# A change to a kernel

A Trainium2 kernel in raw Bass. Each change is traced through the code before it is run; then its result is given, and at the end why.

## The inputs

From the reference program:

~~~python
D_MODEL = 1024
BATCH = 1
SEQ = 512
DEPTH = 2
D_CONV = D_MODEL
CONV_WIDTH = 3
RET_HEADS = 4
RET_QK_DIM = 128
RET_V_DIM = 256
RET_QK = RET_HEADS * RET_QK_DIM
RET_V = RET_HEADS * RET_V_DIM
CHUNK = 128
ROPE_BASE = 10000.0
D_FF = 4 * D_MODEL
EPS = 1e-6
MAX_START = 1024
IN_SIZES = (D_CONV, D_CONV, D_CONV, RET_QK, RET_QK, RET_V, RET_V, D_MODEL, D_MODEL)
D_IN = 3 * D_CONV + 2 * RET_QK + 2 * RET_V + 2 * D_MODEL
DEPTH_2 = 1
GRID_W = 64
CTX_LEN = 256
N_MIXERS = 2
N_MOD = 6
NORM_EPS = 1e-6
NA_HEADS = 16
NA_HEAD_DIM = D_MODEL // NA_HEADS
NA_WIN_H = 8
NA_WIN_W = 16
HY_FILTER_WIDTH = 64
HY_EMB_DIM = 33
HY_BANDS = (HY_EMB_DIM - 1) // 2
HY_SHORT_WIDTH = 3
HY_DECAY_TARGET = 1e-2
HY_SHORT_DECAY_PCT = 0.3
HY_LONG_DECAY_PCT = 1.5
D_FF_2 = 2816
FFN_CONV_WIDTH = 3
_drawn_inputs = setup_inputs
def setup_inputs(seed=0):
    out = dict(first_inputs(seed))
    for name, value in second_inputs(seed + 1).items():
        if name != "x":
            out[name + "_2"] = value
    return out
def setup_inputs(seed=0):
    import zlib
    import numpy as np
    out = dict(_drawn_inputs(seed))
    spreads = {}
    factors = {'ret_norm': 6.576,
     'norm_final': 2.727,
     'l0_norm1_2': 7.842,
     'l0_na_q_gain_2': 8.0,
     'l0_na_k_gain_2': 8.0,
     'l0_na_rpb_2': 8.0,
     'l0_ffn_conv_b_2': 31.567,
     'l0_norm2_2': 8.0}
    for name, (base, spread) in spreads.items():
        noise = np.random.default_rng([zlib.crc32(name.encode()), seed]).standard_normal(out[name].shape)
        drawn = base * np.exp(spread * noise) if base else spread * noise
        out[name] = __import__('jax').numpy.asarray(drawn.astype(out[name].dtype))
    for name, factor in factors.items():
        out[name] = (out[name] * factor).astype(out[name].dtype)
    return out
~~~

## The kernel

This version passes the check below. Parts that the changes do not touch are left out, as marked.

~~~python
from contextlib import ExitStack
import numpy as np
import concourse.bass as bass
from concourse import mybir
F32 = mybir.dt.float32
F32R = mybir.dt.float32r
I32 = mybir.dt.int32
ACT = mybir.ActivationFunctionType
ALU = mybir.AluOpType
AX_X = mybir.AxisListType.X
P = 128
D = 1024
DT = D // P
S = 512
# ... lines 15 to 64 left out
CTX = 256
GRID_W, GRID_H = 64, S // 64
NH, HD = 16, 64
WIN = 16
CT = CTX // P
TILES = NH // 2
STEPS = TOK
KEYS = 256
# ... lines 73 to 76 left out
MASKS = sum(REAL_KEYS)
# ... lines 78 to 85 left out
V_STARTS = [0, 64, 192, 320, 384]
# ... lines 87 to 97 left out
ATT_JOBS = 3 * TILES
# ... lines 99 to 129 left out
def build(nc, x, ctx_in, weights, mod_weights, params, positions, decay, key_mask, rpb, block_ones, ident, out):
    ROUNDS = weights.shape[0] // RING
    X_PARTS, X_PART = DT // 2, 2
    LATE = 3
    ctx = ExitStack()
    with ctx:
        sem = lambda name: ctx.enter_context(nc.semaphore(name))
        KB = 1024
        base = -(-nc.sbuf_base // 64) * 64
        def at(name, offset, shape, dt=F32):
            return nc.alloc_sbuf_tensor_at(name, [P, *shape], dt, offset=base + offset)
# ... lines 141 to 143 left out
        X = at("X", 0, [DT, S])
# ... lines 145 to 167 left out
        turns = at("turns", 128 * KB, [2, S])
        E = at("E", 104 * KB, [4, S])
        ROOT, SUMSQ = 2, 3
        SQUARES = (2, 0)
        ctx_acc = at("ctx_acc", 106 * KB, [MOD_CTX, P])
        mod_w = at("mod_w", 80 * KB, [MOD_GROUP, BLK])
        ST = at("ST", 112 * KB, [3, 2, S], F32R)
        st_tmp = at("st_tmp", 124 * KB, [2, S])
        V_hi = at("V_hi", 80 * KB, [TOK, RH * RV], F32R)
        V_lo = at("V_lo", 96 * KB, [TOK, RH * RV], F32R)
        z_pos = at("z_pos", 124 * KB, [S], I32)
        z = at("z", 48 * KB, [2, S + 4])
        HC_hi = at("HC_hi", 48 * KB, [DT, CTX], F32R)
        HC_lo = at("HC_lo", 56 * KB, [DT, CTX], F32R)
        HC_lo_f = at("HC_lo_f", 56 * KB, [DT, CTX])
        ctx_sb = at("ctx_sb", 64 * KB, [DT, CTX])
        both_gains = at("both_gains", 211 * KB + 64, [2 * DT])
        weigh_roots = at("weigh_roots", 211 * KB + 128, [DT])
        eps_sq = at("eps_sq", 211 * KB + 192, [1])
        SUM1, SQUARES1 = 2, (0, 1)
        q_hi = at("q_hi", 96 * KB, [2, S], F32R)
        q_lo = at("q_lo", 100 * KB, [2, S], F32R)
        q_lo_f = at("q_lo_f", 100 * KB, [2, S])
        k_hi = at("k_hi", 104 * KB, [2 * HEAD_KEYS + S - CTX], F32R)
        k_lo = at("k_lo", 110 * KB, [2 * HEAD_KEYS + S - CTX], F32R)
        k_lo_f = at("k_lo_f", 110 * KB, [2 * HEAD_KEYS + S - CTX])
        v_sb = at("v_sb", 116 * KB, [2, 7, P])
        prob = at("prob", 123 * KB, [2, S])
        pt = at("pt", 127 * KB, [2, 4, 2, P])
        toeplitz = at("toeplitz", 135 * KB, [2, REACH])
        mask_sb = at("mask_sb", 137 * KB, [MASKS])
        block_sb = at("block_sb", 137 * KB + 4 * MASKS, [P])
        ident_sb = at("ident_sb", 137 * KB + 4 * (MASKS + P), [P])
        sq_q = at("sq_q", 137 * KB + 4 * (MASKS + 2 * P), [S])
# ... lines 202 to 207 stand in the diff
        ctx_sum = at("ctx_sum", 218 * KB, [CTX])
        ctx_root = at("ctx_root", 219 * KB, [CTX])
        gated = at("gated", 112 * KB, [2, S + 2])
        conv = at("conv", 120 * KB, [2, S])
        gains = at("gains", 204 * KB + 4 * PARAMS + 512 + 8 * MOD_TILES + 128, [3 * DT + 8])
        stat = at("stat", 204 * KB + 4 * PARAMS + 512 + 8 * MOD_TILES + 256, [12])
        MIN, SUM, INV, IDLE = 0, 2, 4, 6
        CTX_BANK, SUM_BANK, SCORE_BANKS, TURN_BANK, OUT_BANK = 2, 3, (4, 5), 6, 7
        ps = ctx.enter_context(nc.psum_tensor("ps", [P, 8, 512], F32))
        NORM_BANK, MOD_BANK, TOKEN_BANK = 4, 5, 6
        RET_BANKS, VAR_BANK = (4, 5, 1), 0
        O_BANKS = (2, 6)
        EARLY_BANKS = (0, 6)
        w_loaded = [sem(f"w_loaded{q}") for q in range(RING)]
        w_hi_ready = sem("w_hi_ready")
        w_lo_ready = sem("w_lo_ready")
        jobs_done = sem("jobs_done")
        bank_free = sem("bank_free")
        tiles_ready = sem("tiles_ready")
        ev_ready = sem("ev_ready")
        ss_ready = sem("ss_ready")
        ms_ready = sem("ms_ready")
        rt_ready = sem("rt_ready")
        h_scaled = sem("h_scaled")
        h_high = sem("h_high")
        sc_ready = sem("sc_ready")
        st_ready = sem("st_ready")
        pv_done = sem("pv_done")
        o_copied = sem("o_copied")
        var_ready = sem("var_ready")
        squares_added = sem("squares_added")
        dev_ready = sem("dev_ready")
        x_loaded = [sem(f"x_loaded{j}") for j in range(X_PARTS)]
        x_squared = sem("x_squared")
        sq_done = sem("sq_done")
        mod_read = sem("mod_read")
        both_ready = sem("both_ready")
        weights_ready = sem("weights_ready")
        sq1_done = sem("sq1_done")
        u_ready = sem("u_ready")
        ss1_ready = sem("ss1_ready")
        last_squared = sem("last_squared")
        ms1_ready = sem("ms1_ready")
        rt1_ready = sem("rt1_ready")
        ctx_loaded = sem("ctx_loaded")
        ctx_squared = sem("ctx_squared")
        par_loaded = sem("par_loaded")
        decay_loaded = sem("decay_loaded")
        angles_ready = sem("angles_ready")
        sines_ready = sem("sines_ready")
        cond_sig = sem("cond_sig")
        mod_loaded = sem("mod_loaded")
        mod_summed = sem("mod_summed")
        mod_used = sem("mod_used")
        late_loaded = sem("late_loaded")
        toep_loaded = [sem("toep_loaded0"), sem("toep_loaded1")]
        ctx_ss_ready = sem("ctx_ss_ready")
        ctx_ms_ready = sem("ctx_ms_ready")
        ctx_rt_ready = sem("ctx_rt_ready")
        hc_scaled = sem("hc_scaled")
        hc_high = sem("hc_high")
        hc_ready = sem("hc_ready")
        ctx_mm = sem("ctx_mm")
        sq_ready = {kind: sem(f"sq_{kind}_ready") for kind in ("kc", "k", "q")}
        raw_copied = {kind: sem(f"raw_{kind}_copied") for kind in ("kc", "k", "q")}
        sum_ready = {kind: sem(f"sum_{kind}_ready") for kind in ("kc", "k", "q")}
        root_ready = {kind: sem(f"root_{kind}_ready") for kind in ("kc", "k", "q")}
        item_ready = {kind: sem(f"item_{kind}_ready") for kind in ("kc", "k", "q")}
        vt_ready = sem("vt_ready")
# ... lines 277 to 282 stand in the diff
        exp_ready = sem("exp_ready")
        inv_ready = sem("inv_ready")
        prob_ready = sem("prob_ready")
        turned = sem("turned")
        pt_ready = sem("pt_ready")
        weighed = sem("weighed")
        o_split = sem("o_split")
        conv_ready = sem("conv_ready")
        out_stored = sem("out_stored")
        by_group = mod[:, :].rearrange("p (g s w) -> p g s w", s=MOD_GROUP, w=2)
        def vector(which, m=0, who=0):
            if who:
                return mod_ctx[:, (which * DT + m) * 2:(which * DT + m) * 2 + 1]
            at_tile = MOD_ORDER.index(which * DT + m)
            return mod[:, at_tile * 2:at_tile * 2 + 1]
        def all_of(which, who=0):
            if who:
                return mod_ctx[:, 2 * which * DT:2 * (which + 1) * DT].rearrange(
                    "p (g s w) -> p g s w", s=MOD_CTX, w=2)[:, :, :, 0]
            if which < 2:
                g = which * DT // MOD_CTX
                return by_group[:, g:g + DT // MOD_CTX, 0:MOD_CTX, 0]
            first = MOD_ORDER.index(which * DT)
            return mod[:, 2 * first:2 * (first + DT)].rearrange("p (g s w) -> p g s w", s=MOD_CTX, w=2)[:, :, :, 0]
        def by_column(ap):
            return ap.rearrange("p (r c) -> p c r", c=GRID_W)
        def g_kept(m):
            return early[:, m, :] if m < EARLY_G else Cf[:, m, :]
        def in_columns(ap):
            return ap.rearrange("p (c r) -> p c r", r=GRID_H)
        def job_of(T, kind):
            return ATT_JOB + 3 * T + ("k", "q", "v").index(kind)
        def ctx_values(T):
            return ps[:, CTX_BANK, CTX:2 * CTX] if T else ps[:, OUT_BANK, 0:CTX]
        def ctx_sums(T):
# ... lines 318 to 325 left out
        def _(sp):
# ... lines 327 to 345 left out
            for T in range(TILES):
# ... lines 347 to 359 left out
        def _(pool):
            def low(n, q, hi=None, lo=None):
# ... lines 362 to 364 left out
                for c in range(0, BLK, LOW_COLS):
                    last = nc.gpsimd.tensor_tensor(lo[:, c:c + LOW_COLS], w_raw[:, q, c:c + LOW_COLS],
                                                   hi[:, c:c + LOW_COLS].bitcast(F32), ALU.subtract)
                last.then_inc(w_lo_ready, 1)
            def low_rounds(first, last):
                with pool.Fori(first, last) as i:
                    for q in range(RING):
                        low(i * RING + q, q)
            for L in range(DEPTH):
                core = L * LAYER_JOBS + JOB_G + EARLY_G + RING - 1
                low_rounds(L * LAYER_JOBS // RING, core // RING)
                for n in range(core // RING * RING, core):
                    low(n, n % RING)
                for h in range(RH):
                    pool.wait_ge(o_copied, L * RH + (h + 1))
                    nc.gpsimd.tensor_tensor(Alf[:, h, :], Alf[:, h, :], Alf[:, RH + h, :],
                                            ALU.add).then_inc(squares_added, 1)
                for n in range(core, core // RING * RING + RING):
                    low(n, n % RING)
                low_rounds(core // RING + 1, (L + 1) * LAYER_JOBS // RING)
            def head_biases(head):
                if head < 2:
                    pool.wait_ge(bias_cleared, 1)
                pool.wait_ge(toep_loaded[head % 2], (head // 2 + 1) * 16)
                if head >= BIAS_SLOTS:
                    T, a = divmod(head - BIAS_SLOTS, 2)
                    pool.wait_ge(min_ready, 2 * STEPS * T + 2 * (STEPS - 1) + a + 1)
                for kind in range(3):
                    n = REAL_KEYS[kind]
                    o = (head % BIAS_SLOTS) * BIAS_LEN + kind * KEYS + REAL[kind].start
                    t = TOEPLITZ_OFF[kind]
                    last = nc.gpsimd.tensor_tensor(
                        bias[:, o:o + n], mask_sb[:, MASK_OFF[kind]:MASK_OFF[kind] + n],
                        toeplitz[:, head % 2, t:t + n], ALU.subtract)
                last.then_inc(bias_ready, 1)
# ... lines 400 to 412 stand in the diff
                low(WO_JOB + RING + q, q)
            low_rounds(WO_ROUND + 2, ROUNDS)
        @block.tensor
        def _(pe):
            def product(dst, w, xs, start, stop):
                for a, (l, r) in enumerate(((0, 0), (0, 1), (1, 0))):
                    mm = nc.tensor.matmul(dst, w[l], xs[r], start=start and a == 0, stop=stop and a == 2)
                return mm
            def job(n, q, hi, lo, tiles, kt=DT, bank=None):
                pe.wait_ge(w_lo_ready, n + 1)
                pe.wait_ge(bank_free, n + 1)
                for k in range(kt):
                    if tiles is not None:
                        pe.wait_ge(tiles_ready, tiles + (k + 1))
                    mm = product(ps[:, q if bank is None else bank, :], (w_hi[:, q, k * P:(k + 1) * P], w_lo[:, q, k * P:(k + 1) * P]),
                                 (hi[:, k, :], lo[:, k, :]), k == 0, k == kt - 1)
                mm.then_inc(jobs_done, 1)
            def jobs(n0, count, hi, lo, tiles, kt=DT):
                with pe.Fori(0, count // RING) as i:
                    for q in range(RING):
                        job(n0 + i * RING + q, q, hi, lo, tiles, kt)
            def norm_sum(v, by_token=False):
                pe.wait_ge(ss_ready, v + 1)
                if by_token:
                    for t in range(TOK):
                        nc.tensor.matmul(ps[:, TOKEN_BANK, 2 * t:2 * t + 2], E[:, SUMSQ, t * P:(t + 1) * P],
                                         ones[:, 0:2], start=True, stop=True)
                nc.tensor.matmul(ps[:, NORM_BANK, :], ones[:, :], E[:, SUMSQ, :], start=True,
                                 stop=True).then_inc(ms_ready, 1)
            def value_jobs(L, n0, tiles):
                pe.wait_ge(bank_free, n0 + RING)
                for i in range(V_JOBS // RING):
                    if i == 1:
                        pe.wait_ge(rt_ready, 2 * L + 1)
# ... lines 447 to 511 left out
            pe.sem_inc(jobs_done, RING)
            pe.sem_inc(bank_free, RING)
            pe.sem_inc(mod_used, 1)
# ... lines 515 to 566 left out
            def dense(T, kind, first, last):
                n = job_of(T, kind)
                if first == 0:
                    pe.wait_ge(w_lo_ready, n + 1)
                    if kind == "k" and T:
                        pe.wait_ge(sq_ready["q"], T)
                    if kind == "q" and T:
                        pe.wait_ge(vt_ready, 2 * T)
                    if kind == "v":
                        pe.wait_ge(sq_ready["k"], T + 1)
                for k in range(first, last):
                    if T == 0 and kind == "k":
                        pe.wait_ge(tiles_ready, ATT_TILE + (k + 1))
                    mm = product(ps[:, n % 2, :], weight_tiles(n, k), (H_hi[:, k, :], H_lo[:, k, :]),
                                 k == 0, k == DT - 1)
                if last == DT:
                    mm.then_inc(jobs_done, 1)
            def dense_ctx(T, kind):
                n = job_of(T, kind)
                pe.wait_ge(w_lo_ready, n + 1)
                if kind == "k":
                    pe.wait_ge(sq_ready["kc"], T)
                    if T > 1:
                        pe.wait_ge(vt_ready, 2 * T)
                    if T == 0:
                        pe.wait_ge(bank_free, ATT_JOB - 1 + RING)
                elif T:
                    pe.wait_ge(root_ready["kc"], T + 1)
                dst = ctx_values(T) if kind == "v" else ps[:, CTX_BANK, 0:CTX]
                for k in range(DT):
                    if T == 0 and kind == "k":
                        pe.wait_ge(hc_ready, k + 1)
                    mm = product(dst, weight_tiles(n, k), (HC_hi[:, k, :], HC_lo[:, k, :]), k == 0, k == DT - 1)
                mm.then_inc(ctx_mm, 1)
            def head_sums(T, kind):
                pe.wait_ge(sq_ready[kind], T + 1)
                if kind == "kc":
                    dst, src = ctx_sums(T), sq_kc
                    pe.wait_ge(vt_ready, 2 * T)
                elif kind == "k":
                    dst, src = ps[:, SUM_BANK, :], sq_k
                    pe.wait_ge(v_ready, 2 * T)
                    if T == 0:
                        pe.wait_ge(root_ready["kc"], 1)
# ... lines 611 to 617 stand in the diff
                    pe.wait_ge(root_ready["q"], T + 1)
                else:
                    pe.wait_ge(v_ready, 2 * T + 1)
                for c, tile in enumerate(range(4) if part == 0 else range(4, 7)):
                    if tile < len(V_STARTS):
                        src = vt[:, V_STARTS[tile]:V_STARTS[tile] + P]
                    else:
                        src = vt_ctx[:, (tile - 5) * P:(tile - 4) * P]
                    mm = nc.tensor.transpose(ps[:, SUM_BANK, c * P:(c + 1) * P], src, ident_sb[:, :])
                mm.then_inc(v_mm, 1)
            def scores(g):
                T, i = divmod(g, STEPS)
                if i == 0:
                    for kind in ("k", "q", "kc"):
                        pe.wait_ge(item_ready[kind], T + 1)
                if g:
                    pe.wait_ge(min_ready, 2 * g)
                step = S - KEY0[i]
                first = (T % 2) * HEAD_KEYS + KEY0[i]
                for a, (l, r) in enumerate(((0, 0), (0, 1), (1, 0))):
                    for head in range(2):
                        rows = slice(HD * head, HD * head + HD)
                        mm = nc.tensor.matmul(
                            ps[:, SCORE_BANKS[head], :], (q_hi, q_lo)[l][rows, T % 2, i * P:(i + 1) * P],
                            (k_hi, k_lo)[r][rows, first:first + 2 * step].rearrange("p (a n) -> p a n", n=step)[:, :, 0:KEYS],
                            start=a == 0, stop=a == 2)
                        if a == 2:
                            mm.then_inc(s_ready, 1)
            def turn(g, head):
                pe.wait_ge(prob_ready, 2 * g + head + 1)
                if 2 * g + head:
                    pe.wait_ge(pt_ready, 2 * g + head)
                for c, at_col in enumerate(CHUNK_COLS[g % STEPS]):
                    mm = nc.tensor.transpose(ps[:, TURN_BANK, c * P:(c + 1) * P], prob[:, head, at_col:at_col + P],
                                             ident_sb[:, :])
# ... lines 653 to 671 left out
            def output(m, first, last):
                if first == 0:
                    pe.wait_ge(w_lo_ready, WO_JOB + m + 1)
                    if m == 0:
                        pe.wait_ge(sq_ready["q"], TILES)
                    else:
                        pe.wait_ge(vt_ready, 2 * TILES)
                    if m == 3:
                        pe.wait_ge(v_ready, 2 * TILES)
                for k in range(first, last):
                    pe.wait_ge(o_split, k + 1)
                    mm = product(ps[:, m, :], weight_tiles(WO_JOB + m, k), (B_hi[:, k, :], A_lo[:, k, :]),
                                 k == 0, k == DT - 1)
                if last == DT:
                    mm.then_inc(jobs_done, 1)
            def split_sum(v, last, count):
                pe.wait_ge(ss_ready, v + 1)
                nc.tensor.matmul(ps[:, NORM_BANK, :], ones[:, :], E[:, SUMSQ, :], start=True, stop=False)
                pe.wait_ge(last, count)
                nc.tensor.matmul(ps[:, NORM_BANK, :], ones[:, :], E[:, 0, :], start=False,
                                 stop=True).then_inc(ms_ready, 1)
            dense_ctx(0, "k")
            pe.wait_ge(ctx_rt_ready, 1)
            split_sum(2 * DEPTH, sq_done, 2 * DEPTH * DT)
            pe.wait_ge(ss1_ready, 1)
            nc.tensor.matmul(ps[:, TOKEN_BANK, :], ones[:, :], early[:, SUM1, :], start=True,
                             stop=True).then_inc(ms1_ready, 1)
            pe.wait_ge(late_loaded, 16 * LATE)
            dense_ctx(0, "v")
            head_sums(0, "kc")
            dense_ctx(1, "k")
            for k in range(DT):
                dense(0, "k", k, k + 1)
                dense(0, "q", k, k + 1)
            head_sums(0, "k")
            dense(0, "v", 0, DT)
            head_sums(0, "q")
            dense(1, "k", 0, DT)
            turn_values(0, 0)
            dense(1, "q", 0, 2)
            turn_values(0, 1)
# ... lines 713 to 720 stand in the diff
                    g = STEPS * t + p
                    turn(g, 0)
                    if T < TILES:
                        if p == 0:
                            dense(T, "q", 5, 7)
                        if p == 1:
                            dense(T, "v", 3, 5)
                    if after < TILES:
                        if p == 2:
                            dense(after, "k", 2, 4)
                        if p == 3:
                            dense(after, "q", 0, 2)
                    if t == TILES - 2 and p == 2:
                        output(0, 0, 2)
                    if t == TILES - 2 and p == 3:
                        output(0, 5, 6)
                        output(1, 0, 1)
                    if t == TILES - 1 and p == 0:
                        output(1, 4, 6)
                    if t == TILES - 1 and p == 1:
                        output(2, 3, 5)
                    if t == TILES - 1 and p >= 2:
                        output(3, 2 * p - 2, 2 * p)
                    turn(g, 1)
                    if g + 1 < TILES * STEPS:
                        scores(g + 1)
                    if p % 2:
                        weigh(t, p // 2)
                    if T < TILES:
# ... lines 750 to 757 stand in the diff
                            turn_values(T, 0)
                    if after < TILES:
                        if p == 1:
                            dense(after, "k", 0, 2)
                        if p == 2:
                            dense_ctx(after, "k")
                            dense(after, "k", 4, 6)
                            turn_values(T, 1)
# ... lines 766 to 773 stand in the diff
                    if t == TILES - 2 and p == 3:
                        output(1, 1, 4)
                    if t == TILES - 1 and p == 0:
                        output(2, 0, 3)
                    if t == TILES - 1 and p == 1:
                        output(2, 5, 6)
                        output(3, 0, 2)
            for m in range(WO_AHEAD):
                output(m, 6, 7)
            for m in range(WO_AHEAD):
                output(m, 7, DT)
            pe.wait_ge(w_lo_ready, WO_JOB + WO_AHEAD + 1)
            pe.wait_ge(bank_free, WO_JOB + WO_AHEAD + 1)
            for k in range(DT):
                mm = product(ps[:, 0, :], (wo_hi[:, k * P:(k + 1) * P], wo_lo[:, k * P:(k + 1) * P]),
                             (B_hi[:, k, :], A_lo[:, k, :]), k == 0, k == DT - 1)
            mm.then_inc(jobs_done, 1)
            for m in range(WO_AHEAD + 1, DT):
                job(WO_JOB + m, m % RING, B_hi, A_lo, None)
            split_sum(2 * DEPTH + 1, last_squared, 1)
            n, tile = FF2_ROUND * RING, ATT_TILE + 2 * DT
            for g, kt in enumerate(FF2_GROUPS):
                hi, lo = ((A_hi, A_lo), (B_hi, B_lo))[g % 2]
                if g == 0:
                    pe.wait_ge(w_lo_ready, n + 2)
                    pe.wait_ge(bank_free, n + 2)
                    for k in range(DT):
                        pe.wait_ge(tiles_ready, ATT_TILE + DT + k + 1)
                        for q in range(2):
                            mm = product(ps[:, q, :], weight_tiles(n + q, k), (H_hi[:, k, :], H_lo[:, k, :]),
                                         k == 0, k == DT - 1)
                            if k == DT - 1:
                                mm.then_inc(jobs_done, 1)
                    for q in range(2, RING):
                        job(n + q, q, H_hi, H_lo, None)
# ... lines 809 to 815 left out
        def _(act):
# ... lines 817 to 835 left out
            def evacuate(r, q, func, dst):
                act.wait_ge(jobs_done, r * RING + (q + 1 + RING))
                nc.scalar.activation(dst, ps[:, q, :], func).then_inc(ev_ready, 1)
            def gate(r, s, src, dst):
                act.wait_ge(bank_free, r * RING + (s + 1 + RING))
                nc.scalar.activation(dst, src, ACT.Sigmoid).then_inc(ev_ready, 1)
            def gates(dst):
                def epilogue(r, i, s):
                    if s % 2 == 0:
                        gate(r, s, dst[:, s, :], dst[:, s, :])
                return epilogue
            def root(v, dst, by_token=False):
# ... lines 848 to 851 left out
                nc.scalar.activation(dst, ps[:, NORM_BANK, :], ACT.Sqrt, bias=eps[:, :],
# ... lines 853 to 856 left out
            def final_parts(n, m):
                act.wait_ge(bank_free, n + m + RING + 1)
                nc.scalar.activation(E[:, SQUARES[m % 2] if m else SUMSQ, :], X[:, m, :], ACT.Square,
                                     scale=weigh_roots[:, m:m + 1]).then_inc(sq_done, 1)
                nc.scalar.activation(early[:, SQUARES1[m % 2] if m else SUM1, :], X[:, m, :], ACT.Square).then_inc(sq1_done, 1)
                nc.scalar.activation(in_columns(Hlf[:, m, :]), by_column(X[:, m, :]), ACT.Copy,
                                     scale=both_gains[:, m:m + 1]).then_inc(u_ready, 1)
            def stream_parts(n, m, base, L):
                act.wait_ge(bank_free, n + m + RING + 1)
                stream_high(m, base, L)
                nc.scalar.activation(E[:, SQUARES[m % 2] if m else SUMSQ, :], X[:, m, :], ACT.Square).then_inc(sq_done, 1)
# ... lines 868 to 885 left out
            for j in range(X_PARTS):
# ... lines 887 to 892 left out
                nc.scalar.activation(Af[:, part, :], X[:, part, :], ACT.Square).then_inc(x_squared, 1)
            nc.scalar.activation(cond[:, :, :], par[:, PAR_COND:PAR_COND + 2 * DT], ACT.Sigmoid).then_inc(cond_sig, 1)
            act.dma_start(decay_sb[:, :, :], decay).then_inc(decay_loaded, 16)
            for L in range(DEPTH):
# ... lines 897 to 911 left out
                for h in range(RH):
                    act.wait_ge(pv_done, L * (RH * TOK) + TOK * (h + 1))
                    for t in range(2):
                        nc.scalar.activation(Clf[:, 2 * h + t, :], ps[:, O_BANKS[h % 2] + t, :], ACT.Copy)
                        sq = nc.scalar.activation(Alf[:, h + RH * t, :], ps[:, O_BANKS[h % 2] + t, :], ACT.Square)
# ... lines 917 to 929 left out
                for g in range(FF_GROUPS):
# ... lines 931 to 936 left out
                    elif L == DEPTH - 1 and g == FF_GROUPS - 1:
# ... lines 938 to 941 left out
                        for m in range(DT):
                            ahead(rg + m // RING, m % RING)
                            if m == 0:
                                act.wait_ge(ctx_loaded, 16)
                                nc.scalar.activation(ctx_sq[:, :, :], ctx_sb[:, :, :], ACT.Square).then_inc(ctx_squared, 1)
# ... lines 947 to 951 left out
                                ctx_high(m - 6)
                    else:
                        phase(rg, DT // RING)
                    if g < FF_GROUPS - 1:
                        phase(rg + DT // RING, DT // RING)
                    else:
                        for m in range(DT):
                            ahead(rg + (DT + m) // RING, m % RING)
                            if L < DEPTH - 1:
                                stream_parts(rg * RING + DT, m, PAR_NORM1, L + 1)
                            else:
                                if m < 6:
                                    ctx_high(2 + m)
                                final_parts(rg * RING + DT, m)
            act.wait_ge(jobs_done, ATT_JOB + RING)
            act.wait_ge(mod_used, DEPTH * FF_GROUPS + 1)
            act.dma_start(mask_sb[:, :], key_mask).then_inc(late_loaded, 16)
            act.dma_start(block_sb[:, :], block_ones).then_inc(late_loaded, 16)
            act.dma_start(ident_sb[:, :], ident).then_inc(late_loaded, 16)
            for side in range(2):
                act.dma_start(toeplitz[:, side, :], rpb[side]).then_inc(toep_loaded[side], 16)
            squared = {"kc": sq_kc, "k": sq_k, "q": sq_q}
            def projected(T, kind):
                if kind == "kc":
                    return ps[:, CTX_BANK, 0:CTX], k_lo_f[:, (T % 2) * HEAD_KEYS + S:(T % 2 + 1) * HEAD_KEYS]
                if kind == "k":
                    return ps[:, job_of(T, kind) % 2, :], k_lo_f[:, (T % 2) * HEAD_KEYS:(T % 2) * HEAD_KEYS + S]
                return ps[:, job_of(T, kind) % 2, :], q_lo_f[:, T % 2, :]
            def squares(T, kind):
                src, raw = projected(T, kind)
                if kind == "kc":
                    act.wait_ge(ctx_mm, 2 * T + 1)
                else:
                    act.wait_ge(jobs_done, job_of(T, kind) + RING + 1)
# ... lines 986 to 992 stand in the diff
                nc.scalar.activation(squared[kind][:, :], src, ACT.Sqrt, bias=eps[:, :],
                                     scale=1.0 / HD).then_inc(root_ready[kind], 1)
            def exponential(g, head):
                act.wait_ge(min_ready, 2 * g + head + 1)
                nc.scalar.activation(prob[:, head, :], prob[:, head, :], ACT.Exp,
                                     bias=stat[:, MIN + head:MIN + head + 1], scale=-1.0,
                                     accum_out=stat[:, SUM + head:SUM + head + 1]).then_inc(exp_ready, 1)
            def divide(g, head):
                act.wait_ge(inv_ready, 2 * g + head + 1)
                nc.scalar.activation(prob[:, head, :], prob[:, head, :], ACT.Copy,
                                     scale=stat[:, INV + head:INV + head + 1]).then_inc(prob_ready, 1)
            def copy_turned(g, head):
                act.wait_ge(turned, 2 * g + head + 1)
                if g % 2 == 0 and g:
                    act.wait_ge(weighed, g // 2)
                nc.scalar.activation(pt[:, head, :, g % 2, :],
                                     ps[:, TURN_BANK, :].rearrange("p (c n) -> p c n", n=P),
                                     ACT.Copy).then_inc(pt_ready, 1)
            act.wait_ge(ms_ready, 2 * DEPTH + 1)
            nc.scalar.activation(in_columns(rstd_sq[:, :]), by_column(ps[:, NORM_BANK, :]), ACT.Sqrt, bias=eps_sq[:, :],
                                 scale=1.0 / D).then_inc(rt_ready, 1)
            ahead_at(ATT_JOB + 3)
            squares(0, "kc")
            act.wait_ge(ms1_ready, 1)
            nc.scalar.activation(rstd[:, :], ps[:, TOKEN_BANK, :], ACT.Sqrt, bias=eps[:, :],
                                 scale=1.0 / D).then_inc(rt1_ready, 1)
            head_roots(0, "kc")
            high_parts(0, SH1)
            squares(0, "k")
            squares(0, "q")
            head_roots(0, "k")
            act.wait_ge(ctx_mm, 2)
            head_roots(0, "q")
            ahead_at(ATT_JOB + 4)
            ahead_at(ATT_JOB + 5)
            squares(1, "k")
            squares(1, "kc")
# ... lines 1030 to 1033 left out
            head_roots(1, "kc")
            head_roots(1, "k")
            for t in range(TILES):
                T, after = t + 1, t + 2
                for p in range(STEPS):
                    g = STEPS * t + p
                    copy_turned(g, 0)
                    if p == 3 and after < TILES:
                        squares(after, "kc")
                        squares(after, "k")
                    copy_turned(g, 1)
                    if p == 1 and T < TILES:
                        if t == 0:
                            act.wait_ge(ctx_mm, 2)
                        ahead_at(job_of(after, "k"))
                    if g + 1 < TILES * STEPS:
                        for head in range(2):
                            exponential(g + 1, head)
                        if p == 0 and T < TILES:
# ... lines 1053 to 1055 left out
                    if p == 0 and T < TILES:
                        head_roots(T, "q")
                    if p == 3 and after < TILES:
                        head_roots(after, "kc")
                        head_roots(after, "k")
                    if T < TILES and p == 1:
                        ahead_at(job_of(after, "k") + 1)
                    if T < TILES and p == 2:
                        ahead_at(job_of(after, "k") + 2)
                    if t == TILES - 2 and p == 3:
                        ahead_at(WO_JOB + 3)
                    if t == TILES - 1 and p == 1:
# ... lines 1068 to 1094 left out
        def _(dve):
            fence = dve.drain
            V = nc.vector
            def split(whole, hi, lo, ready=tiles_ready):
# ... lines 1099 to 1101 left out
                V.tensor_tensor(lo, whole, hi.bitcast(F32), ALU.subtract).then_inc(ready, 1)
# ... lines 1103 to 1106 left out
            def sum_squares(m):
                fence()
                square = V.tensor_tensor(E[:, 0 if m else SUMSQ, :], X[:, m, :], X[:, m, :], ALU.mult)
                if m == 0 or m == DT - 1:
                    return square
                fence()
                return V.tensor_tensor(E[:, SUMSQ, :], E[:, SUMSQ, :], E[:, 0, :], ALU.add)
            def stream_low(v, m, gain):
                dve.wait_ge(h_high, v * DT + (m + 1))
                V.scalar_tensor_tensor(out=H_lo[:, m, :], in0=X[:, m, :], scalar=gain(m), in1=H_hi[:, m, :].bitcast(F32),
                                       op0=ALU.mult, op1=ALU.subtract).then_inc(tiles_ready, 1)
# ... lines 1118 to 1129 left out
            def finish_last(m):
# ... lines 1131 to 1136 left out
                if m:
                    last = V.tensor_tensor(early[:, SUM1, :], early[:, SUM1, :], early[:, SQUARES1[m % 2], :], ALU.add)
# ... lines 1139 to 1185 left out
            pair_sum = lambda dst, a, b: V.tensor_tensor(Af[:, dst:dst + 2, :], Af[:, a:a + 2, :], Af[:, b:b + 2, :], ALU.add)
# ... lines 1187 to 1214 left out
            for L in range(DEPTH):
# ... lines 1216 to 1246 left out
                def gate_in(r, q, dst):
                    job_done(r, q)
                    V.tensor_tensor(dst, ps[:, q, :], rstd[:, :], ALU.mult).then_inc(bank_free, 1)
# ... lines 1250 to 1356 left out
                def ctx_low(m):
                    dve.wait_ge(hc_high, m + 1)
                    V.scalar_tensor_tensor(out=HC_lo[:, m, :], in0=HC_lo_f[:, m, :], scalar=vector(SH1, m, 1),
                                           in1=HC_hi[:, m, :].bitcast(F32), op0=ALU.add,
                                           op1=ALU.subtract).then_inc(hc_ready, 1)
# ... lines 1362 to 1454 left out
            def shifted_low(m, count, shift):
                dve.wait_ge(h_high, (DEPTH * 2 + (shift == SH2)) * DT + count + 1)
                V.scalar_tensor_tensor(out=H_lo[:, m, :], in0=Hlf[:, m, :], scalar=vector(shift, m),
                                       in1=H_hi[:, m, :].bitcast(F32), op0=ALU.add,
                                       op1=ALU.subtract).then_inc(tiles_ready, 1)
# ... lines 1460 to 1483 left out
            dve.sem_inc(bias_cleared, 1)
            first_stream()
            def item_parts(T, kind):
                if kind == "q":
                    return [x[:, T % 2, :] for x in (q_lo_f, q_hi, q_lo)]
                first = (T % 2) * HEAD_KEYS + (S if kind == "kc" else 0)
                return [x[:, first:first + (CTX if kind == "kc" else S)] for x in (k_lo_f, k_hi, k_lo)]
            def item_scaled(T, kind):
                root, gain = {"kc": (sq_kc, par[:, PAR_KG:PAR_KG + 1]), "k": (sq_k, par[:, PAR_KG:PAR_KG + 1]),
                              "q": (sq_q, gains[:, 3 * DT:3 * DT + 1])}[kind]
# ... lines 1494 to 1497 left out
                dve.wait_ge(raw_copied[kind], T + 1)
                V.scalar_tensor_tensor(out=whole, in0=whole, scalar=gain, in1=root[:, :], op0=ALU.mult, op1=ALU.mult)
            def item_split(T, kind):
                whole, hi, lo = item_parts(T, kind)
                split(whole, hi, lo, item_ready[kind])
            def least(g):
                T, i = divmod(g, STEPS)
                for head in range(2):
                    if i == 0:
                        dve.wait_ge(bias_ready, 2 * T + head + 1)
                    dve.wait_ge(s_ready, 2 * g + head + 1)
                    V.memset(stat[:, IDLE + head:IDLE + head + 1], 0.0)
                    V.tensor_tensor_reduce(prob[:, head, :].rearrange("p (a n) -> p a n", n=KEYS),
                                           ps[:, SCORE_BANKS[head], :].rearrange("p (a n) -> p a n", n=KEYS),
                                           head_bias(2 * T + head, KIND[i]), 1.0, BIG, ALU.add, ALU.min,
                                           stat[:, MIN + head:MIN + head + 1]).then_inc(min_ready, 1)
            def inverses(g):
                for head in range(2):
                    dve.wait_ge(exp_ready, 2 * g + head + 1)
                    V.reciprocal(stat[:, INV + head:INV + head + 1], stat[:, SUM + head:SUM + head + 1]).then_inc(inv_ready, 1)
            def values_out(T):
                n = job_of(T, "v")
                dve.wait_ge(jobs_done, n + RING + 1)
                V.tensor_copy(vt[:, :], ps[:, n % 2, :]).then_inc(vt_ready, 1)
                dve.wait_ge(ctx_mm, 2 * T + 2)
                V.tensor_copy(vt_ctx[:, :], ctx_values(T)).then_inc(vt_ready, 1)
            def values_turned(T, part):
                first, count = 4 * part, 4 - part
                dve.wait_ge(v_mm, 2 * T + part + 1)
                V.tensor_copy(v_sb[:, T % 2, first:first + count, :].rearrange("p a v -> p (a v)"),
                              ps[:, SUM_BANK, 0:count * P]).then_inc(v_ready, 1)
            def output(T):
                dve.wait_ge(weighed, 2 * T + 2)
                V.tensor_copy(B_hi[:, T, :], ps[:, OUT_BANK, :])
# ... lines 1532 to 1537 stand in the diff
            item_split(0, "k")
            values_out(0)
            item_scaled(0, "q")
            item_split(0, "q")
            values_turned(0, 0)
            values_turned(0, 1)
            least(0)
            inverses(0)
            for t in range(TILES):
                T = t + 1
                for p in range(STEPS):
                    g = STEPS * t + p
                    if T < TILES:
                        if p == 0:
                            item_scaled(T, "kc")
                            item_split(T, "kc")
                    if g + 1 < TILES * STEPS:
                        least(g + 1)
                    if T < TILES and p == 2:
                        values_turned(T, 0)
                    if g + 1 < TILES * STEPS:
                        inverses(g + 1)
                    if T < TILES:
                        if p == 0:
                            item_scaled(T, "k")
                            item_split(T, "k")
                        if p == 1:
                            values_out(T)
                            item_scaled(T, "q")
                            item_split(T, "q")
                        if p == 2:
                            values_turned(T, 1)
                    if p == 3:
                        output(t)
                        final_norm(t)
            dve.sem_inc(bank_free, ATT_JOBS)
# ... lines 1574 to 1625 left out
    at = 3 * DT
# ... lines 1627 to 1658 left out
def key_masks():
    masks = []
    for tile, kind in ((0, 0), (1, 1), (3, 2)):
        qc = tile * (P // GRID_H) + np.arange(P) // GRID_H
        kc = (KEY0[tile] + np.arange(KEYS)) // GRID_H
        first = np.clip(qc - WIN // 2, 0, GRID_W - WIN)[:, None]
        masks.append(np.where((kc >= first) & (kc < first + WIN), 0.0, MASKED)[:, REAL[kind]])
# ... lines 1666 to 1717 left out
~~~

## The check

Each version is built for the chip and then run in the instruction-level simulator with its race detector on. The run must end, and the outputs must be finite and agree with the reference within bounds. A version can fail by a data race, a semaphore race, a deadlock, NaN or inf, wrong values, a read of memory that it has not written, or a refusal by the build. The simulator fills memory that was never written with NaN and refuses most reads of bytes that still belong to an earlier tile.

## Change 1, to the kernel above

~~~diff
--- before.py
+++ after.py
@@ -202,6 +202,9 @@
         sq_kc = at("sq_kc", 139 * KB + 4 * (MASKS + 2 * P), [CTX])
         sq_k = at("sq_k", 78 * KB, [S])
         vt = at("vt", 94 * KB, [S])
+        square_hi = {"k": at("k_square_hi", 212 * KB, [S], F32R), "q": at("q_square_hi", 216 * KB, [S], F32R)}
+        square_lo = {"k": at("k_square_lo", 214 * KB, [S], F32R), "q": at("q_square_lo", 218 * KB, [S], F32R)}
+        block_r = at("block_r", 220 * KB + 512, [P], F32R)
         bias = at("bias", 192 * KB, [BIAS_SLOTS * BIAS_LEN + CTX])
         vt_ctx = at("vt_ctx", 203 * KB, [CTX])
         ctx_sq = at("ctx_sq", 72 * KB, [DT, CTX])
@@ -277,6 +280,8 @@
         v_mm = sem("v_mm")
         v_ready = sem("v_ready")
         bias_cleared = sem("bias_cleared")
+        square_low = {kind: sem(f"square_{kind}_low") for kind in ("k", "q")}
+        block_copied = sem("block_copied")
         bias_ready = sem("bias_ready")
         s_ready = sem("s_ready")
         min_ready = sem("min_ready")
@@ -400,13 +405,24 @@
             for n in range(ATT_JOB, ATT_JOB + 3):
                 low(n, n % RING)
             pool.wait_ge(late_loaded, 16 * LATE)
+            def low_square(T, kind):
+                pool.wait_ge(sq_ready[kind], T + 1)
+                nc.gpsimd.tensor_tensor(square_lo[kind][:, :], {"k": sq_k, "q": sq_q}[kind][:, :],
+                                        square_hi[kind][:, :].bitcast(F32), ALU.subtract).then_inc(square_low[kind], 1)
             for T in range(TILES):
                 n = ATT_JOB + 3 * T + 3
+                if T:
+                    low_square(T, "q")
                 low(n, n % RING)
                 head_biases(2 * T)
+                if T == 0:
+                    low_square(0, "k")
+                    low_square(0, "q")
                 low(n + 1, (n + 1) % RING)
                 head_biases(2 * T + 1)
                 low(n + 2, (n + 2) % RING)
+                if T + 1 < TILES:
+                    low_square(T + 1, "k")
             low(WO_JOB + 3, 3)
             low(WO_JOB + WO_AHEAD, 0, wo_hi[:, :], wo_lo[:, :])
             for q in range(1, RING):
@@ -611,7 +627,14 @@
                 else:
                     dst, src = ps[:, SUM_BANK, :], sq_q
                     pe.wait_ge(root_ready["k"], T + 1)
-                nc.tensor.matmul(dst, block_sb[:, :], src[:, :], start=True, stop=True).then_inc(sum_ready[kind], 1)
+                if kind == "kc":
+                    nc.tensor.matmul(dst, block_sb[:, :], src[:, :], start=True, stop=True).then_inc(sum_ready[kind], 1)
+                else:
+                    pe.wait_ge(block_copied, 1)
+                    nc.tensor.matmul(dst, block_r[:, :], square_hi[kind][:, :], start=True, stop=False)
+                    pe.wait_ge(square_low[kind], T + 1)
+                    nc.tensor.matmul(dst, block_r[:, :], square_lo[kind][:, :], start=False,
+                                     stop=True).then_inc(sum_ready[kind], 1)
             def turn_values(T, part):
                 if part == 0:
                     pe.wait_ge(vt_ready, 2 * T + 2)
@@ -713,8 +736,8 @@
             scores(0)
             dense(1, "q", 2, 3)
             head_sums(1, "kc")
+            dense(1, "q", 3, 5)
             head_sums(1, "k")
-            dense(1, "q", 3, 5)
             for t in range(TILES):
                 T, after = t + 1, t + 2
                 for p in range(STEPS):
@@ -750,8 +773,8 @@
                         if p == 0:
                             dense(T, "q", 7, DT)
                             dense_ctx(T, "v")
+                            dense(T, "v", 0, 3)
                             head_sums(T, "q")
-                            dense(T, "v", 0, 3)
                         if p == 1:
                             dense(T, "v", 5, DT)
                         if p == 2:
@@ -766,8 +789,8 @@
                             dense(after, "k", 6, DT)
                         if p == 3:
                             head_sums(after, "kc")
+                            dense(after, "q", 2, 5)
                             head_sums(after, "k")
-                            dense(after, "q", 2, 5)
                     if t == TILES - 2 and p == 2:
                         output(0, 2, 5)
                         turn_values(T, 1)
@@ -986,7 +1009,11 @@
                 if T:
                     act.wait_ge(item_ready[kind], T)
                 nc.scalar.activation(raw, src, ACT.Copy).then_inc(raw_copied[kind], 1)
-                nc.scalar.activation(squared[kind][:, :], src, ACT.Square).then_inc(sq_ready[kind], 1)
+                if kind == "kc":
+                    nc.scalar.activation(sq_kc[:, :], src, ACT.Square).then_inc(sq_ready[kind], 1)
+                else:
+                    nc.scalar.activation(squared[kind][:, :], src, ACT.Square)
+                    nc.scalar.activation(square_hi[kind][:, :], src, ACT.Square).then_inc(sq_ready[kind], 1)
             def head_roots(T, kind):
                 act.wait_ge(sum_ready[kind], T + 1)
                 src = ctx_sums(T) if kind == "kc" else ps[:, SUM_BANK, :]
@@ -1532,6 +1559,8 @@
                 fence()
                 V.tensor_tensor(A_lo[:, T, :], ps[:, OUT_BANK, :], B_hi[:, T, :].bitcast(F32),
                                 ALU.subtract).then_inc(o_split, 1)
+            dve.wait_ge(late_loaded, 16 * LATE)
+            V.tensor_copy(block_r[:, :], block_sb[:, :]).then_inc(block_copied, 1)
             item_scaled(0, "kc")
             item_split(0, "kc")
             item_scaled(0, "k")
~~~

### Trace

1. The diff, in order.
- Allocations: `k_square_hi` 212–214 KB, `k_square_lo` 214–216, `q_square_hi` 216–218, `q_square_lo` 218–220, `block_r` 220.5–221, all F32R.
- Semaphores: `square_low` for k and q, and `block_copied`.
- Pool: `low_square(T, kind)` writes `square_lo`. It runs for (0,k) and (0,q) inside trip 0, for q at the start of trips 1..7, and for k at the end of trips 0..6.
- PE: the k and q head sums become two F32R matmuls into bank 3.
- PE order: `dense(1,"q",3,5)`, `dense(T,"v",0,3)` and `dense(after,"q",2,5)` move ahead of a head sum.
- ACT: k and q squares are written twice, as fp32 and as F32R. `sq_ready` moves to the second write.
- DVE: copies `block_sb` to `block_r` after `late_loaded` reaches 48.

2. Does the new memory overlap live data? `q_square_lo` covers exactly `ctx_sum` (218 KB) and `ctx_root` (219 KB). Those serve the context norm. The q lower part is written only after `sq_ready["q"]` reaches 1, which follows `dense(0,"q")`. PE reached that after `dense_ctx(0,"k")`, with `pe.wait_ge(hc_ready, k + 1)` for all eight tiles, so the context rows were already normalised. `both_gains`, `weigh_roots` and `eps_sq` end just above 211 KB + 192. `bias` begins at 192 KB and `vt_ctx` ends at 204 KB.

3. What held 212–218 KB before? The address of `early` is left out. The three 2 KB slots that `SUM1, SQUARES1 = 2, (0, 1)` name would fit 6 KB. If they are there, its last use is the `ms1_ready` matmul reading `early[:, SUM1, :]`. ACT waits `ms1_ready` 1 before `squares(0, "k")`, and slots 0 and 1 were folded into SUM1 before `ss1_ready`. That placement would be safe. Whether another omitted tensor sits there or at 220.5 KB cannot be told. The end is base + 221 KB, 1 KB more than the old visible end of 220 KB. The skill's SBUF page gives 224 KiB active per partition and about 208 after the DMA scratch, but the passing layout already lies above 208. The base value is not printed, though 3 KB remain below the active size.

4. Are the operands legal? Both matmul inputs are F32R, written as F32R by ACT, Pool or DVE. The output is 512 fp32 columns, one bank. `low_square` touches only SBUF, so the rule that GpSimd cannot reach PSUM is kept. The Pool form, fp32 minus a bitcast F32R into an F32R output, is that of `low`. Numerically, `block_r` holds block ones, exact when rounded, and hi + lo recovers the square up to the rounding of lo.

5. Is one increment enough for two ACT writes? The PSUM page states that the ScalarE queue is strict FIFO. The increment hangs on the second write, after the first on that queue. The same shape exists where `Clf` is written and only the following `Alf` activation is kept as `sq`. Pool, which reads both, waits for `sq_ready` at T+1.

6. Can the Sqrt overwrite `sq_k` while Pool reads it? `head_roots` waits `sum_ready[kind]` T+1. PE raises it only after `pe.wait_ge(square_low[kind], T + 1)`, so Pool's read has ended. For reuse, at T=1 ACT writes `k_square_hi` after `head_roots(0,"k")` saw `sum_ready` 1; PE's reads of hi and lo are over. Pool's rewrite of `k_square_lo` waits `sq_ready["k"]` 2, behind the same fact. Trip 7 repeats this with 8. The DVE read of the root closes by `act.wait_ge(item_ready[kind], T)`.

7. Does the accumulation hold? The first matmul has `start=True, stop=False` and the second `start=False`; only a wait stands between. MATMULs complete in program order. Bank 3's earlier readers are covered by `v_ready` 2T for k, with `root_ready["kc"]` 1 at T=0, and `root_ready["k"]` T+1 for q. The sum's reader, ACT, waits for the second matmul's increment.

8. Does the start-up hang?
- Pool does low(ATT+3), whose high half comes from `ahead_at(ATT_JOB + 3)` early on ACT, then `head_biases(0)`, then `low_square(0,"k")` and (0,"q").
- Those need ACT's squares(0,k) and (0,q), both placed before `head_roots(0,"k")`. These need jobs ATT and ATT+1, whose weights are already lowered. `dense_ctx(1,"k")` needs low(ATT+3), also already done.
- PE's `head_sums(0,"k")` also needs `block_copied`. DVE raises it after `first_stream()` and late_loaded 48, before any attention item.
- The suspicious edge: `ahead_at(ATT_JOB + 4)` follows `head_roots(0,"q")`, which needs `square_low["q"]` 1. Pool produces that before low(ATT+4). Had it come after, a cycle would form; the placement avoids it.

9. Does `head_sums(1,"k")` hang? `square_low["k"]` 2 comes after low(ATT+4), `head_biases(1)` and low(ATT+5). ACT issues `ahead_at(ATT_JOB + 5)` before `squares(1, "k")`, and ring slot ATT+1 is free after `dense(0,"q")`. `dense(1,"k")` is complete. No edge returns to this sum.

10. Middle trip, T=4, with t=3.
- At p=0 PE runs `dense(4,"q",7,DT)`, `dense_ctx(4,"v")`, `dense(4,"v",0,3)`, then the q sum. Pool ended trip 3 with low of job (4,v) and `low_square(4,"k")`, then waits at `low_square(4,"q")` for `sq_ready["q"]` 5. ACT's q-squares lines are partly omitted, but stand before its printed `head_roots(T, "q")` at p=0 and need the q dense PE has finished.
- Next Pool needs job (5,k)'s high half, from `ahead_at(job_of(after, "k"))` at p=1, then `head_biases(8)` and (9). Their `min_ready` need is at most 8·3+8=32, given by least(15) at p=2. DVE needs biases of tile 4 at least(16), p=3. The order holds for two or three slots.
- Job (5,v) arrives at ACT p=2 and `low_square(5,"k")` needs `squares(after,"k")` at p=3. PE finished `dense(5,"k",6,DT)` beforehand. PE's k sum ends p=3, after `scores(g+1)`, so nothing the Pool needs is behind it.

11. The last trip: `low_square(7,"q")` comes at trip 7 start and no k follows. Each kind totals 8, matching waits 1..8. The trip then continues to WO weights as before.

12. Do moved denses collide? `dense(after,"q")` uses bank n % 2 other than k's, with its `vt_ready` wait taken at first==0. `dense(T,"v",0,3)` takes `sq_ready["k"]` T+1, now raised after the last read of the k bank. Neither touches bank 3. The v weights were lowered before `low_square(T,"k")`, so the earlier v start waits on nothing new.

13. Block copy: DVE waits the full 48 of three DMAs, so shared counting is harmless. The kc sum keeps `block_sb`.

14. Weighing: no printed line gives a fault. The riskiest access is Pool's read of `sq_k`/`sq_q` before the in-place Sqrt, closed by the `square_low` wait ahead of `sum_ready`. Residual doubt is the unprinted occupants of 212–221 KB. The forecast is a pass.

Verdict before the run: it passes the check (chance of passing: 83 in 100).

### Result

The version passed the check. It also gave the right result on a Trainium2 chip.

## Why change 1 passed

A near version read memory that it had not written, or went out of bounds:

~~~text
RuntimeError: Attempt to read data for sbuf tensor k_square_hi_118 (id: 75) accessed memory that's potentially conflicting with
  - early_81 (line 140, 
~~~

From that version to this one:

~~~diff
--- before.py
+++ after.py
@@ -281,5 +281,4 @@
         v_ready = sem("v_ready")
         bias_cleared = sem("bias_cleared")
-        square_high = {kind: sem(f"square_{kind}_high") for kind in ("k", "q")}
         square_low = {kind: sem(f"square_{kind}_low") for kind in ("k", "q")}
         block_copied = sem("block_copied")
@@ -408,5 +407,5 @@
             pool.wait_ge(late_loaded, 16 * LATE)
             def low_square(T, kind):
-                pool.wait_ge(square_high[kind], T + 1)
+                pool.wait_ge(sq_ready[kind], T + 1)
                 nc.gpsimd.tensor_tensor(square_lo[kind][:, :], {"k": sq_k, "q": sq_q}[kind][:, :],
                                         square_hi[kind][:, :].bitcast(F32), ALU.subtract).then_inc(square_low[kind], 1)
@@ -1015,7 +1014,5 @@
                 else:
                     nc.scalar.activation(squared[kind][:, :], src, ACT.Square)
-                    square = nc.scalar.activation(square_hi[kind][:, :], src, ACT.Square)
-                    square.then_inc(sq_ready[kind], 1)
-                    act.sem_inc(square_high[kind], 1)
+                    nc.scalar.activation(square_hi[kind][:, :], src, ACT.Square).then_inc(sq_ready[kind], 1)
             def head_roots(T, kind):
                 act.wait_ge(sum_ready[kind], T + 1)
~~~

The weakest spot is Pool's first read of `square_hi["k"]` in `low_square`. The order rests on `pool.wait_ge(sq_ready[kind], T + 1)` together with `nc.scalar.activation(square_hi[kind][:, :], src, ACT.Square).then_inc(sq_ready[kind], 1)`. The increment hangs on the ACTIVATE that writes the buffer, so it fires when that write completes.

The near version made Pool wait on `square_high`, raised by a separate `act.sem_inc(square_high[kind], 1)`. The PSUM page of the Trainium skill gives the rule: semaphore ops are sequencer instructions, and the sequencer waits only until earlier instructions are dispatched. The increment could therefore fire before the square was written.

The message names a read of `k_square_hi` that conflicts with `early`, so `early` shares those bytes and still held them. It is cut off before the reader. Pool's subtract is likely, since `head_sums` on PE waits on `sq_ready[kind]`, which was attached to the write in both versions.

The other orders hold in the print. The in-place Sqrt waits on `sum_ready`, which PE raises only after `square_low`. The Pool placement of `low_square(0, "q")` before `low(n + 1, ...)` avoids a cycle with `ahead_at(ATT_JOB + 4)`.

The trace in hindsight. The forecast was right. Step 5 decided it: it found the increment attached to the second ACT write and Pool waiting on it, the order the near version lost. It did not discuss what a detached increment would do, and step 14 ranked the in-place Sqrt as riskier. Recounts agree: 8 low squares per kind, 48 for `late_loaded`, 32 for `min_ready` at `least(15)`. Step 3 guessed at the place of `early`; the message confirms the overlap, and the passing run settles the other unseen occupants of 212 to 221 KB. Steps 9 and 10 also leaned on left-out lines, the ring and bias slot counts and the q squares on ACT.

To carry over. When a new consumer on another engine is given a semaphore, check that the increment is attached to the engine instruction that writes the buffer or to a later compute instruction of that engine, not issued as a separate sequencer op after it with no covering wait or drain between. Check this first where the buffer reuses another tensor's bytes.
